# A change to a kernel

A Trainium2 kernel in Tile. Each change is traced through the code before it is run; then its result is given, and at the end why.

## The inputs

From the reference program:

~~~python
D_MODEL = 1024
BATCH = 1
SEQ = 256
DEPTH = 1
GRID_W = 64
CTX_LEN = 256
RMS_EPS = 1e-6
D_MIX = 2 * D_MODEL
HEAD_DIM = 64
SSD_WIDTH = D_MIX // 2
SSD_HEADS = SSD_WIDTH // HEAD_DIM
SSD_GROUPS = 4
SSD_HPG = SSD_HEADS // SSD_GROUPS
SSD_STATE = 128
SSD_CONV = 5
SSD_CHUNK = 128
SSD_CONV_DIM = SSD_WIDTH + 2 * SSD_GROUPS * SSD_STATE
HY_WIDTH = D_MIX - SSD_WIDTH
HY_HEADS = HY_WIDTH // HEAD_DIM
HY_ORDER = 2
HY_SHORT = 3
HY_EMB = 33
HY_BANDS = (HY_EMB - 1) // 2
HY_HIDDEN = 64
HY_TARGET = 1e-2
HY_FAST_DECAY = 0.3
HY_SLOW_DECAY = 1.5
HY_MAX_DECAY = math.log(HY_TARGET) / HY_FAST_DECAY
HY_MIN_DECAY = math.log(HY_TARGET) / HY_SLOW_DECAY
PEER_HEADS = 8
PEER_KEYS = 128
PEER_EXPERTS = PEER_KEYS * PEER_KEYS
PEER_TOPK = 16
PEER_DKEY = 256
PEER_BLOCK = 128
OFF_XBC = SSD_WIDTH
OFF_DT = OFF_XBC + SSD_CONV_DIM
OFF_HY = OFF_DT + 2 * SSD_HEADS
D_IN_PROJ = OFF_HY + (HY_ORDER + 1) * HY_WIDTH
DEPTH_2 = 2
CHUNK = 64
D_MIX_2 = D_MODEL
A_HEADS = 6
A_HEAD_DIM = 64
def setup_inputs(seed=0):
    out = dict(first_inputs(seed))
    for name, value in second_inputs(seed + 1).items():
        if name != "x":
            out[name + "_2"] = value
    return out
def setup_inputs(seed=0):
    import zlib
    import numpy as np
    out = dict(_drawn_inputs(seed))
    spreads = {}
    factors = {'ssd_d': 3.331,
     'ssd_norm': 3.019,
     'a_w_up_2': 7.981,
     'a_ln_b_2': 3.832,
     'a_v_down_2': 4.089,
     'a_v_up_2': 4.314,
     'c_ln_g_2': 3.414,
     'c_ln_b_2': 12.549}
    for name, (base, spread) in spreads.items():
        noise = np.random.default_rng([zlib.crc32(name.encode()), seed]).standard_normal(out[name].shape)
        drawn = base * np.exp(spread * noise) if base else spread * noise
        out[name] = jnp.asarray(drawn.astype(out[name].dtype))
    for name, factor in factors.items():
        out[name] = (out[name] * factor).astype(out[name].dtype)
    return out
~~~

## The kernel

This version passes the check below. Parts that the changes do not touch are left out, as marked.

~~~python
from contextlib import ExitStack
import math
import numpy as np
import concourse.bass as bass
import concourse.tile as tile
from concourse import mybir
F32 = mybir.dt.float32
F32R = mybir.dt.float32r
U32 = mybir.dt.uint32
I32 = mybir.dt.int32
AF = mybir.ActivationFunctionType
ALU = mybir.AluOpType
AX = mybir.AxisListType
PSUM = bass.MemoryType.PSUM
P = 128
T = 256
D = 1024
# ... lines 18 to 26 left out
    def __init__(self):
        self.parts, self.at, self.n = [], {}, 0
    def add(self, name, a):
        a = np.asarray(a, np.float32)
        self.at[name] = (self.n, a.shape[1])
# ... lines 32 to 34 left out
        return np.ascontiguousarray(np.concatenate(self.parts, axis=1))
# ... lines 36 to 42 left out
    tri = [np.eye(P), s <= t, s < t, s >= t, s > t, np.ones((P, P)),
           np.broadcast_to(s % 32 == 0, (P, P)), (s // 64) == (t // 64)]
# ... lines 45 to 49 left out
    rows = lambda a: a.reshape(-1, P, a.shape[1]).transpose(1, 0, 2).reshape(P, -1)
# ... lines 51 to 103 left out
    left = set(range(len(gens)))
# ... lines 105 to 114 left out
def blend(main, side, n_main, n_side):
    done = 0
    for i, _ in enumerate(main):
        while done < (i + 1) * n_side // n_main:
            next(side, None)
            done += 1
    for _ in side:
        pass
class Halves:
    def __init__(self, parts):
        self.parts = parts
    def __getitem__(self, at):
        rows, cols = at
# ... lines 128 to 130 left out
class K:
    def __init__(self, ctx, tc, ins, pk_at, rw_at, dbg=None):
        self.ctx, self.tc, self.nc, self.ins = ctx, tc, tc.nc, ins
        self.pk_at, self.rw_at = pk_at, rw_at
        self.dbg = dbg
        self.more, self.turn_f, self.turn_h = None, 0, 0
        pool = lambda **k: ctx.enter_context(tc.tile_pool(**k))
        self.const = pool(name="const", bufs=1)
        self.stream = pool(name="stream", bufs=1)
        self.small = pool(name="small", bufs=1)
        self.dram = pool(name="dram", bufs=1, space=bass.MemoryType.DRAM)
        nc = self.nc
        npk = ins["pk"].shape[1]
        self.pk_t = self.const.tile([P, npk], F32, name="pk_t")
        nc.sync.dma_start(self.pk_t, ins["pk"])
        self.tri_t = self.const.tile([P, 8 * P], F32, name="tri")
        nc.sync.dma_start(self.tri_t, ins["k_tri"])
        self.rows = self.const.tile([P, D], F32, name="rows")
        self.gains = iter(("mix_norm_g.0", "ffn_norm_g.0", "mix_norm_g.1", "ffn_norm_g.1"))
        self.eps = self.const.tile([P, 1], F32, name="eps")
        nc.vector.memset(self.eps, 1e-6)
        self.mhalf = self.const.tile([P, 4], F32, name="mhalf")
        nc.vector.memset(self.mhalf, -0.5)
    def tri(self, name):
        i = TRI[name]
        return self.tri_t[:, i * P:(i + 1) * P]
# ... lines 157 to 159 left out
    def row(self, name, i=0, n=None, parts=P):
        o, w = self.rw_at[name]
        n = w if n is None else n
        return self.ins["rw"][0:1, o + i:o + i + n].to_broadcast([parts, n])
    def next_gain(self):
        n = next(self.gains, None)
        if n is not None:
            self.nc.sync.dma_start(self.rows, self.row(n))
    def show(self, name, ap):
        if self.dbg is not None and name in self.dbg:
            self.nc.sync.dma_start(self.dbg[name], ap)
    def split(self, src, wh, wl):
        nc = self.nc
        nc.scalar.copy(wh, src)
        nc.vector.tensor_tensor(wl, src, wh.bitcast(F32), ALU.subtract)
    def piece(self, n=1024, name="w"):
        pool, bufs, tag = self.stream, 4, "wf"
        if self.more is not None:
            i = self.turn_f % (4 + self.more[1])
            if i * 4 // (4 + self.more[1]) == (i + 1) * 4 // (4 + self.more[1]):
# ... lines 180 to 188 stand in the diff
            i = self.turn_h % m
            if i * 2 // m == (i + 1) * 2 // m:
                n, pool, bufs, tag = 1024, self.more[0], self.more[2], "2"
        self.turn_h += 1
        hs, ls = [], []
        for i in range(1024 // n):
            hs.append(pool.tile([P, n], F32R, name=name + "h", tag="wh" + tag, bufs=bufs))
# ... lines 196 to 201 stand in the diff
        nc.tensor.matmul(out, lh, rl, start=False, stop=False)
        nc.tensor.matmul(out, ll, rh, start=False, stop=stop)
    def rows_product(self, po, blocks, first, last):
        for tb in range(2):
            ts_ = slice(tb * P, (tb + 1) * P)
            for i, (ah, al, wh, wl) in enumerate(blocks):
                for nh in range(2):
                    ns = slice(nh * 512, (nh + 1) * 512)
                    self.mm3(po[tb * 2 + nh], ah[:, ts_], al[:, ts_], wh[:, ns], wl[:, ns], first and i == 0, last and i == len(blocks) - 1)
# ... lines 211 to 215 left out
    def rstd(self, pst, groups, n, heads=1, eps=1e-6, floor=None):
        nc = self.nc
        c, ng = groups[0][0].shape[0], len(groups)
        ones = self.tri("one")[:c, 0:1] if heads == 1 else self.tri("b64")[:, 0:P:64]
        m = ng * 2 * heads
        pss = pst([P, 4], "pss")
        for g, terms in enumerate(groups):
            for t in range(2):
                o = (g * 2 + t) * heads
                for i, v in enumerate(terms):
                    nc.tensor.matmul(pss[:, o:o + heads], v[:, t * P:(t + 1) * P], ones, start=i == 0, stop=i == len(terms) - 1)
# ... lines 227 to 238 left out
                    nc.tensor.matmul(out[h * w:(h + 1) * w, g, t * P:(t + 1) * P], r[:, o:o + 1].to_broadcast([P, w]), self.tri("id"),
                                     start=True, stop=True)
# ... lines 241 to 263 left out
def transpose_blocks(k, pst, src, nblk, evac):
    nc = k.nc
    for b0 in range(0, nblk, 4):
        pt = pst([P, 4, P], "pt")
        for j in range(4):
            nc.tensor.transpose(pt[:, j, :], src[:, (b0 + j) * P:(b0 + j + 1) * P], k.tri("id"))
# ... lines 270 to 289 left out
        self.k, self.x_t = k, x_t
        nc, ins = k.nc, k.ins
# ... lines 292 to 325 left out
    def pst(self, shape, name, tag="m"):
        return self.ps.tile(shape, F32, name=name, tag=tag, bufs=2)
# ... lines 328 to 354 left out
        def evac(b0, pt):
            v = pt.rearrange("p b (g s r) -> p b s g r", g=4, s=2)[:, :, :, :, 0]
            nc.vector.tensor_reduce(m, v, AX.X, ALU.add)
            nc.vector.tensor_tensor(m, m, k.pk("b_mod", nb * 4, 4)[:, :, None].to_broadcast([P, 4, 2]), ALU.add)
# ... lines 359 to 365 left out
        nc.tensor.matmul(pb, k.tri("sel"), mp, start=True, stop=True)
# ... lines 367 to 378 left out
            def evac(b0, pt, b=b):
                nc.vector.tensor_copy(xnT[:, b0:b0 + 4, b * P:(b + 1) * P], pt)
# ... lines 381 to 397 left out
    def project(self, blk, cols, tag="pj"):
        k = self.k
        out = self.pst([P, 512], "pv", tag)[:, :cols]
        wh, wl = k.load_split(k.ins["w_in"][blk])
# ... lines 402 to 416 left out
        k, nc, pst = self.k, self.k.nc, self.pst
# ... lines 418 to 432 left out
            nc.tensor.transpose(pd4[:, b, :], dtT[:, b * P:(b + 1) * P], k.tri("id")[:32, :32])
# ... lines 434 to 445 left out
        pr = pst([16, 2, T], "pr")
# ... lines 447 to 458 left out
        for i, (c, dr, terms) in enumerate(self.combos):
# ... lines 460 to 463 left out
        for i, (c, dr, _) in enumerate(self.combos[:6]):
            nc.vector.tensor_tensor(wst[:, i, :], wst[:, i, :], dt[:, c, dr * 16:dr * 16 + 16], ALU.mult)
    def t4(self, shape, name):
        return self.s.tile(shape, F32, name=name, tag="t4", bufs=3)
    def t2(self, shape, name):
        return self.s.tile(shape, F32, name=name, tag="t2", bufs=6)
    def t1(self, shape, name):
        return self.s.tile(shape, F32, name=name, tag="t1", bufs=4)
    def ahead(self, shape, name, size):
        return self.s.tile(shape, F32, name=name, tag="p%d" % size, bufs=2)
# ... lines 474 to 492 left out
        k, nc, pst, dt, wst = self.k, self.k.nc, self.pst, self.dt, self.wst
        BT, xsT, CT, sz = self.pre
        bt = self.t2([P, 4, P], "bt")
        pt = pst([P, 4, P], "pbt")
        for b in range(4):
            nc.tensor.transpose(pt[:, b, :], BT.rearrange("p j t -> p (j t)")[:, b * P:(b + 1) * P], k.tri("id"))
# ... lines 499 to 504 left out
                    nc.tensor.transpose(pt[:, j, i, :], xsT[:, i].rearrange("p j t -> p (j t)")[:, (b + j) * P:(b + j + 1) * P], k.tri("id"))
# ... lines 506 to 547 left out
                    nc.tensor.matmul(pR[:, j], k.tri("id")[:16, h0 + j:h0 + j + 1].to_broadcast([16, P]), self.csr[:, dr, :], start=True, stop=True)
# ... lines 549 to 582 left out
        k, nc, ins, pst = self.k, self.k.nc, self.k.ins, self.pst
# ... lines 584 to 599 left out
        for nh in range(2):
# ... lines 601 to 642 left out
        k, nc, pst, dft = self.k, self.k.nc, self.pst, self.dft
        uT = self.pre
        cs = slice(g * 256, g * 256 + 256)
# ... lines 646 to 651 left out
                    nc.tensor.transpose(pt[:, tb, i], z[:, i, tb::2], k.tri("id"))
# ... lines 653 to 702 left out
            oh = self.w.tile([P, T], F32R, name="oh", tag="oh", bufs=2)
# ... lines 704 to 709 left out
        nc, x_t = self.k.nc, self.x_t
# ... lines 711 to 713 left out
                mx = self.w.tile([P, 512], F32, name="mx", tag="mp", bufs=2)
# ... lines 715 to 726 left out
NPAIR = sum(n * m for _, n, m in RUNS)
class Carve:
    def __init__(self, big, first, last):
        self.v = big[:, first:last].rearrange("p e t -> p (e t)")
        self.o, self.have, self.turn = 0, {}, {}
    def tile(self, shape, dtype, name, n=2):
        size = 1
        for x in shape[1:]:
            size *= x
        i = self.turn.get(name, 0)
        self.turn[name] = (i + 1) % n
        if (name, i) not in self.have:
            assert self.o + size <= self.v.shape[1]
            self.have[name, i] = self.o
            self.o += size
        o = self.have[name, i]
        v = self.v[:, o:o + size]
        if dtype != F32:
            v = v.bitcast(dtype)
        dims = " ".join("abcde"[:len(shape) - 1])
        return v.rearrange("p (%s) -> p %s" % (dims, dims), **dict(zip("abcde", shape[1:]))) if len(shape) > 2 else v
class Phase2:
    def __init__(self, k, x_t, s2, b2, g2):
        self.k, self.x_t = k, x_t
        nc, ins, tc = k.nc, k.ins, k.tc
        with tc.tile_pool(name="p2ps", bufs=1, space=PSUM) as self.ps, tc.tile_pool(name="p2w", bufs=1) as self.w:
            self.A = self.w.tile([P, P, T], F32, name="A")
            self.g4 = self.w.tile([P, 16, 4, 16], F32, name="g4")
            self.xs = k.dram.tile([P, 2, D], F32, name="xs")
            self.G = k.dram.tile([16, P, 2048], F32, name="G")
            nc.sync.dma_start(self.xs, x_t)
            with tc.tile_pool(name="p2t", bufs=1) as self.t:
                self.fh = self.t.tile([P, 8, T], F32R, name="fh")
                self.fl = self.t.tile([P, 8, T], F32R, name="fl")
                self.iota = self.t.tile([P, P], F32, name="iota")
                nc.sync.dma_start(self.iota, ins["k_iota"])
                self.norm(x_t, s2, b2)
                side = chain(self.select(), self.gates())
                for e in range(P):
                    for _ in range(4):
                        next(side, None)
                    self.up(e)
                for _ in side:
                    pass
                nc.sync.dma_start(self.g4, self.gate_rows(0, 4))
            with tc.tile_pool(name="p2g", bufs=1) as self.t:
                self.down()
            self.finish(g2)
    def pst(self, shape, name, tag="m"):
        return self.ps.tile(shape, F32, name=name, tag=tag, bufs={"pj": 2, "m": 2, "acc": 4}[tag])
# ... lines 777 to 785 left out
            def evac(b0, pt, b=b):
                h = k.stream.tile([P, 4, P], F32, name="hm", tag="wf", bufs=4)
                for j in range(4):
                    d = b0 + j
                    nc.vector.tensor_scalar(h[:, j], pt[:, j], s2[:, d:d + 1], b2[:, d:d + 1], ALU.mult, ALU.add)
                at = slice(b0, b0 + 4), slice(b * P, (b + 1) * P)
                k.split(h, self.fh[:, *at], self.fl[:, *at])
# ... lines 793 to 795 left out
        wh, wl = k.load_split(src)
# ... lines 797 to 848 left out
                    hot = t.tile([P, 16, NPAIR], F32, name="hot")
# ... lines 850 to 866 left out
            top = t.tile([P, 8], F32, name="top")
# ... lines 868 to 872 left out
            s = t.tile([P, 8], F32, name="gs")
# ... lines 874 to 880 left out
                nc.tensor.transpose(pt[:, j], v.rearrange("p h k -> p (h k)"), k.tri("id"))
# ... lines 882 to 886 left out
        rest = self.temps.tile([P, n], F32, name="rest%d" % n)
# ... lines 888 to 894 left out
        pu = self.pst([P, 512], "pu", "pj")[:, :T]
        self.product(k.ins["u"][e], pu)
        nc.scalar.activation(self.A[:, e], pu, AF.Gelu)
    def gates(self):
        k, nc, t = self.k, self.k.nc, self.t
        places = Carve(self.A, 112, P)
        for t0 in range(0, T, 4):
# ... lines 902 to 913 left out
            pg = self.pst([P, 4, P], "pg", "acc")
# ... lines 915 to 924 left out
        self.po = [self.pst([P, 512], "po%d" % i, "acc") for i in range(4)]
# ... lines 926 to 943 left out
    def finish(self, g2):
        k, nc, x_t = self.k, self.k.nc, self.x_t
        for tb in range(2):
# ... lines 947 to 949 left out
            for nh in range(2):
                ns = slice(nh * 512, (nh + 1) * 512)
# ... lines 952 to 959 left out
            fn = k.stream.tile([P, D], F32, name="fn", tag="wf", bufs=4)
            nc.sync.dma_start(fn, k.row("final_norm"))
            nc.vector.scalar_tensor_tensor(x_t[:, tb], y, r, fn, ALU.mult, ALU.mult)
SQ = math.exp(-0.5)
NH = 6
def constants_second():
    i = np.arange(P)
    out = {}
    lev = []
    for j in range(7):
        n = 1 << j
        m = (i[:, None] // (2 * n) == i[None, :] // (2 * n)) & (i[None, :] // n % 2 == 1) & (i[:, None] // n % 2 == 0)
        lev.append(m.astype(np.float32))
    out["k_lev"] = np.concatenate([lev[0].T] + lev, axis=1)
    rot = np.zeros((P, 32), np.float32)
    for j in range(16):
        rot[64 + 16 + j, j] = -1.0
        rot[64 + j, 16 + j] = 1.0
    inv = np.zeros((P, 1), np.float32)
    f = (10000.0 ** (-np.arange(0, 32, 2, dtype=np.float64) / 32)).astype(np.float32)
    inv[64:80, 0] = f
    inv[80:96, 0] = f
    out["k_rope"] = np.concatenate([rot, inv], axis=1)
    q = np.arange(P)[:, None]
# ... lines 984 to 989 stand in the diff
    add = lambda n, a: pk.add("%s.%d" % (n, l), a)
    for n in ("shift_mu", "a_a0", "a_k_k", "a_k_a", "a_ln_g", "a_ln_b", "b_q_norm_g",
              "b_kv_norm_g", "b_out_g", "c_ln_g", "c_ln_b", "c_out_g"):
        add(n, _cols(g(n)))
    add("a_r_k", _cols(g("a_r_k").reshape(-1)))
    add("b_q_head_g", _pad(g("b_q_head_g")[:, None]))
# ... lines 996 to 1003 left out
def host_second(x):
    out = {"positions": x["positions_2"], "a_v_up": x["a_v_up_2"][0]}
    kr = lambda w: np.concatenate([np.zeros((D, 64), np.float32), w[:, 1664:1696], np.zeros((D, 32), np.float32)], axis=1)
    for l in range(2):
        w = x["w_in_2"][l]
        out["w_in2.%d" % l] = _blocks(np.concatenate([w[:, :1664], kr(w), w[:, 1696:]], axis=1)).reshape(18, P, 1024)
        out["w_out2.%d" % l] = x["w_out_2"][l]
        out["a_up.%d" % l] = np.concatenate([x[n + "_2"][l] for n in ("a_w_up", "a_a_up", "a_g_up")], axis=0)
        out["w_uq.%d" % l] = np.ascontiguousarray(x["b_w_uq_2"][l].reshape(2, P, 576).transpose(1, 0, 2)).reshape(P, 1152)
        out["w_ukv.%d" % l] = np.ascontiguousarray(x["b_w_ukv_2"][l].reshape(P, 6, 2, 64).transpose(0, 2, 1, 3)).reshape(P, 768)
# ... lines 1014 to 1022 left out
class Phase3:
    def __init__(self, k, x_t, l, shared):
        self.k, self.x_t, self.l, self.sh = k, x_t, l, shared
        nc, ins, tc = k.nc, k.ins, k.tc
        with tc.tile_pool(name="p3w%d" % l, bufs=1) as self.w:
            self.hh = self.w.tile([P, 8, T], F32R, name="hh")
            self.hl = self.w.tile([P, 8, T], F32R, name="hl")
            with tc.tile_pool(name="p3ps%d" % l, bufs=1, space=PSUM) as self.ps, tc.tile_pool(name="p3m%d" % l, bufs=1) as self.m:
                self.oT = self.w.tile([P, 8, T], F32, name="oT")
                self.norm()
                self.rwkv_pre()
                self.done = set()
                pairs = chain(self.rwkv_pair(0, 0), self.rwkv_pair(2, 0))
                weave((pairs, 1), (self.rwkv_pair(1, 1), 0.6), (chain(self.mla(), self.gmlp()), 0.8), (self.out_proj(), 0.4))
    def pst(self, shape, name, tag="m"):
        return self.ps.tile(shape, F32, name=name, tag="a" if tag == "m" else tag, bufs=2)
    def pk(self, name, i=0, n=1, parts=P):
        return self.k.pk("%s.%d" % (name, self.l), i, n, parts)
    def t(self, shape, name, tag=None):
        return self.m.tile(shape, F32, name=name, tag=tag or name, bufs=1)
    def norm(self, rows_out=None):
        k, nc, gain = self.k, self.k.nc, self.k.rows
        for b in range(2):
# ... lines 1046 to 1052 left out
            def evac(b0, pt, b=b):
                at = slice(b0, b0 + 4), slice(b * P, (b + 1) * P)
                k.split(pt, self.hh[:, *at], self.hl[:, *at])
# ... lines 1056 to 1059 left out
    def product(self, src):
        k = self.k
        out = self.pst([P, 512], "pv", "pj")[:, :T]
        wh, wl = k.load_split(src)
# ... lines 1064 to 1071 left out
    def sums(self, tag, terms, ones, name="pn"):
# ... lines 1073 to 1079 left out
        pst = lambda shape, name: self.pst(shape, name, "a")
# ... lines 1081 to 1109 left out
    def rwkv_pair(self, b, slot):
        k, nc, l, sh = self.k, self.k.nc, self.l, self.sh
        t = lambda shape, name: self.m.tile(shape, F32, name=name, tag="%s_%d" % (name, slot))
        pst = lambda shape, name: self.pst(shape, name, "r%d" % slot)
        sums = lambda terms, ones: self.sums("r%d" % slot, terms, ones)
        lev, up, lo = sh["lev"], self.up, self.lo
        cs = slice(b * P, (b + 1) * P)
# ... lines 1117 to 1123 left out
        pg = pst([P, T], "pg")
# ... lines 1125 to 1131 left out
        pr = k.rstd(pst, [[sq]], 1.0, heads=2, floor=1e-24)
# ... lines 1133 to 1172 left out
        X, XT = t([P, 4, P], "X"), t([P, 4, P], "XT")
# ... lines 1174 to 1218 left out
                    nc.tensor.transpose(pt[:, i], s, k.tri("id"))
# ... lines 1220 to 1270 left out
        pst = lambda shape, name: self.pst(shape, name, "a")
# ... lines 1272 to 1322 left out
        pst = lambda shape, name: self.pst(shape, name, "a")
# ... lines 1324 to 1337 left out
        pr = k.rstd(pst, [[sq[:, 0]], [sq[:, 1]]], 96.0)
# ... lines 1339 to 1341 left out
        pr = pst([P, 2, T], "prot")
# ... lines 1343 to 1350 left out
        mx, sm = t([P, 2], "mx"), t([P, 2], "sm")
# ... lines 1352 to 1369 left out
        pt = pst([P, 2, 2, P], "ptp")
        for qb in range(2):
            for kb in range(qb + 1):
                nc.tensor.transpose(pt[:, qb, kb], p[:, qb, kb * P:(kb + 1) * P], k.tri("id"))
# ... lines 1374 to 1376 left out
        po = pst([P, 2, P], "po")
# ... lines 1378 to 1385 left out
        pst = lambda shape, name: self.pst(shape, name, "a")
# ... lines 1387 to 1437 left out
    def out_proj(self):
# ... lines 1439 to 1443 left out
        for b in order:
            while b == 2 and "pair2" not in self.done:
                yield
            oh = self.w.tile([P, T], F32R, name="oh", tag="oh", bufs=2)
# ... lines 1448 to 1454 left out
        for tb in range(2):
            for nh in range(2):
                ns = slice(nh * 512, (nh + 1) * 512)
                nc.vector.tensor_tensor(x_t[:, tb, ns], x_t[:, tb, ns], po[tb * 2 + nh], ALU.add)
def shared_second(k, pool):
# ... lines 1460 to 1467 left out
    at = pool.tile([P, 2, T], F32, name="attn")
# ... lines 1469 to 1473 left out
    cs = pool.tile([P, T], F32, name="cos")
# ... lines 1475 to 1489 left out
NE = 8
class Dense(Phase3):
    def __init__(self, k, x_t, l):
        self.k, self.x_t, self.l = k, x_t, l
        nc, tc, ins = k.nc, k.tc, k.ins
        with tc.tile_pool(name="p4w", bufs=1) as self.w, tc.tile_pool(name="p4ps", bufs=1, space=PSUM) as self.ps:
# ... lines 1496 to 1498 left out
            k.more = (self.w, 8, 5)
            po = [self.ps.tile([P, 512], F32, name="po%d" % i) for i in range(4)]
            last, blocks = None, []
            for f in range(23):
                if f < 22:
                    g = self.w.tile([P, T], F32, name="g", tag="g", bufs=2)
                    nc.scalar.activation(g, self.product(ins["d_gate"][f]), AF.Silu)
# ... lines 1506 to 1508 left out
                    k.split(g, ah, al)
                if last:
                    blocks.append((*last, *k.load_split(ins["d_down"][f - 1])))
                    if f != 21:
                        k.rows_product(po, blocks, f == 1, f == 22)
                        blocks = []
                last = ah, al
            for tb in range(2):
                for nh in range(2):
                    ns = slice(nh * 512, (nh + 1) * 512)
                    nc.vector.tensor_tensor(x_t[:, tb, ns], x_t[:, tb, ns], po[tb * 2 + nh], ALU.add)
            k.more = None
# ... lines 1521 to 1643 stand in the diff
        for b in range(2):
            nc.tensor.transpose(pt[:, b * P:(b + 1) * P], hot[:, b].bitcast(F32), k.tri("id"))
        nc.scalar.copy(hotT, pt)
# ... lines 1647 to 1663 stand in the diff
        pt = self.pst([P, 4, P], "pta")
        for i in range(4):
            nc.tensor.transpose(pt[:, i], x["a"][:, i * P:(i + 1) * P], k.tri("id"))
# ... lines 1667 to 1696 stand in the diff
        k = K(ctx, tc, ins, pk_at, rw_at)
        x_t = k.const.tile([P, 2, D], F32, name="x_t")
        f = Phase1(k, x_t)
        Phase2(k, x_t, f.s2, f.b2, f.g2)
        with tc.tile_pool(name="second", bufs=1) as pool:
            shared = shared_second(k, pool)
# ... lines 1703 to 1710 stand in the diff
        pack_second(x, l, pk, rw)
    arrays = {**host_first(x), **host_peer(x), **host_second(x), **constants(), **constants_peer(), **constants_second(),
              "pk": pk.array(), "rw": rw.array()}
    return {n: np.ascontiguousarray(a) for n, a in arrays.items()}, pk.at, rw.at
def kernel(**inputs):
    import concourse.bacc as bacc
    from concourse.bass_utils import run_bass_kernel_spmd
    arrays, pk_at, rw_at = host_arrays({n: np.asarray(a) for n, a in inputs.items()})
    nc = bacc.Bacc("TRN2", target_bir_lowering=False, num_devices=1)
    ins = {n: nc.dram_tensor("in_%s_dram" % n.replace(".", "_"), a.shape, mybir.dt.from_np(a.dtype), kind="ExternalInput").ap()
           for n, a in arrays.items()}
    out = nc.dram_tensor("out_0_dram", (T, D), F32, kind="ExternalOutput").ap()
    with tile.TileContext(nc) as tc:
        program(tc, ins, out, pk_at, rw_at)
    r = run_bass_kernel_spmd(nc, [{"in_%s_dram" % n.replace(".", "_"): a for n, a in arrays.items()}], core_ids=[0])
    return r.results[0]["out_0_dram"].reshape(1, T, D)
~~~

## The check

Each version is built for the chip and then run in the instruction-level simulator with its race detector on. The run must end, and the outputs must be finite and agree with the reference within bounds. A version can fail by a data race, a semaphore race, a deadlock, NaN or inf, wrong values, a read of memory that it has not written, or a refusal by the build. The simulator fills memory that was never written with NaN and refuses most reads of bytes that still belong to an earlier tile. Tile gives a tile its slot at its first write; tiles of one tag take their slots in the order in which the code first writes them, while other ready work may be reordered; a deadlock over slots is found when the kernel is built.

## Change 1, to the kernel above

~~~diff
--- before.py
+++ after.py
@@ -180,9 +180,11 @@
                 pool, bufs, tag = self.more[0], self.more[1], "wf2"
         self.turn_f += 1
         return pool.tile([P, n], F32, name=name + "f", tag=tag, bufs=bufs)
-    def load_split(self, dram, name="w"):
+    def load(self, dram, name="w"):
         wf = self.piece(1024, name)
         self.nc.sync.dma_start(wf, dram)
+        return wf
+    def halves(self, wf, name="w"):
         n, pool, bufs, tag = 512, self.stream, 4, ""
         if self.more is not None:
             m = 2 + self.more[2]
@@ -196,6 +198,8 @@
             ls.append(pool.tile([P, n], F32R, name=name + "l", tag="wl" + tag, bufs=bufs))
             self.split(wf[:, i * n:(i + 1) * n], hs[i], ls[i])
         return Halves(hs), Halves(ls)
+    def load_split(self, dram, name="w"):
+        return self.halves(self.load(dram, name), name)
     def mm3(self, out, lh, ll, rh, rl, start, stop):
         nc = self.nc
         nc.tensor.matmul(out, lh, rh, start=start, stop=False)
@@ -984,6 +988,9 @@
     kk = np.arange(T)[None, :]
     m = [np.where(kk // 64 <= (b * P + q) // 64, 0.0, -1e30) for b in range(2)]
     out["k_attn"] = np.concatenate(m, axis=1).astype(np.float32)
+    j = np.arange(P)
+    rows = [j, j % 32] + [np.where(j // 32 % 2 == h, j % 32, -4096) for h in range(2)]
+    out["k_rows"] = np.ascontiguousarray(np.broadcast_to(np.concatenate(rows).astype(np.float32), (P, 4 * P)))
     return out
 def pack_second(x, l, pk, rw):
     g = lambda n: x[n + "_2"][l]
@@ -1521,123 +1528,155 @@
     def pst(self, shape, name, tag="m"):
         return self.ps.tile(shape, F32, name=name, tag=tag, bufs=2)
 class Moe(Phase3):
-    def __init__(self, k, x_t, l):
+    ROWS = (128, 160, 128, 128, 128, 32, 32, 32)
+    def __init__(self, k, x_t, l, out):
         self.k, self.x_t, self.l = k, x_t, l
         nc, tc, ins = k.nc, k.tc, k.ins
         with tc.tile_pool(name="p5w", bufs=1) as self.w, tc.tile_pool(name="p5ps", bufs=1, space=PSUM) as self.ps:
             w = self.w
-            self.iota = w.tile([P, P], F32, name="iota")
-            nc.sync.dma_start(self.iota, ins["k_iota"])
+            self.iota = w.tile([P, 4, P], F32, name="iota")
+            nc.sync.dma_start(self.iota, ins["k_rows"].rearrange("p (n t) -> p n t", n=4))
             self.rh = w.tile([P, 2, D], F32R, name="rh")
             self.rl = w.tile([P, 2, D], F32R, name="rl")
             with tc.tile_pool(name="p5s", bufs=1) as more:
-                k.more = (more, 8, 5)
+                k.more = (more, 10, 4)
                 with tc.tile_pool(name="p5r", bufs=1) as r:
                     self.hh = r.tile([P, 8, T], F32R, name="hh")
                     self.hl = r.tile([P, 8, T], F32R, name="hl")
                     self.norm(lambda b, xn: k.split(xn, self.rh[:, b], self.rl[:, b]))
-                    self.route()
+                    self.route(r)
                 with tc.tile_pool(name="p5e", bufs=1) as self.e:
-                    self.rounds(range(NE), 2, self.pos)
-                    more = [nc.values_load(self.flag[0:1, e:e + 1], min_val=0, max_val=1) for e in range(NE)]
-                    for e in range(NE):
-                        with tc.If(more[e] > 0):
-                            self.second_round(e)
+                    store = lambda: nc.sync.dma_start(out.rearrange("(b p) d -> p b d", p=P), x_t)
+                    self.all_rows()
+                    store()
+                    over = nc.values_load(self.flag[0:1, NE:NE + 1], min_val=0, max_val=1)
+                    with tc.If(over > 0):
+                        each = [nc.values_load(self.flag[0:1, s:s + 1], min_val=0, max_val=1) for s in range(NE)]
+                        for s in range(NE):
+                            with tc.If(each[s] > 0):
+                                self.second_round(s)
+                        store()
                 k.more = None
     def pst(self, shape, name, tag="m"):
-        return self.ps.tile(shape, F32, name=name, tag=tag, bufs={"gu": 4, "m": 2, "dn": 2}[tag])
-    def route(self):
+        return self.ps.tile(shape, F32, name=name, tag=tag, bufs={"gu": 2, "dn": 2, "sg": 2, "m": 1, "x": 1}[tag])
+    def route(self, r):
         k, nc, w = self.k, self.k.nc, self.w
-        rf = w.tile([P, 8, NE], F32, name="rf")
+        rf = r.tile([P, 8, NE], F32, name="rf")
         nc.sync.dma_start(rf, k.ins["router"].rearrange("p (d e) -> p d e", d=8))
-        rH, rL = w.tile([P, 8, NE], F32R, name="rH"), w.tile([P, 8, NE], F32R, name="rL")
+        rH, rL = r.tile([P, 8, NE], F32R, name="rH"), r.tile([P, 8, NE], F32R, name="rL")
         k.split(rf, rH, rL)
-        self.sel = sel = w.tile([P, 2, NE], F32, name="sel")
-        self.gf = gf = w.tile([P, 2, NE], F32, name="gf")
+        io = self.iota[:, 0, :NE]
+        by = r.tile([P, 7, NE], F32, name="by")
         for b in range(2):
             pl = self.pst([P, NE], "pl")
             ts_ = slice(b * P, (b + 1) * P)
             for d in range(8):
                 k.mm3(pl, self.hh[:, d, ts_], self.hl[:, d, ts_], rH[:, d], rL[:, d], d == 0, d == 7)
-            lg = w.tile([P, NE], F32, name="lg", tag="lg", bufs=2)
+            lg = r.tile([P, NE], F32, name="lg", tag="lg", bufs=2)
             nc.vector.tensor_copy(lg, pl)
-            top = w.tile([P, 8], F32, name="top", tag="top", bufs=2)
-            ix = w.tile([P, 8], U32, name="ix", tag="ix", bufs=2)
-            ixf = w.tile([P, 8], F32, name="ixf", tag="ixf", bufs=2)
+            top = r.tile([P, 8], F32, name="top", tag="top", bufs=2)
+            ix = r.tile([P, 8], U32, name="ix", tag="ix", bufs=2)
+            ixf = r.tile([P, 8], F32, name="ixf", tag="ixf", bufs=2)
             nc.vector.max(top, lg)
             nc.vector.max_index(ix, top, lg)
             nc.vector.tensor_copy(ixf, ix)
-            g = w.tile([P, 2], F32, name="g2", tag="g2", bufs=2)
-            d = w.tile([P, 1], F32, name="gd", tag="gd", bufs=2)
+            g = r.tile([P, 2], F32, name="g2", tag="g2", bufs=2)
+            d = r.tile([P, 1], F32, name="gd", tag="gd", bufs=2)
             nc.vector.tensor_tensor(d, top[:, 1:2], top[:, 0:1], ALU.subtract)
             nc.scalar.activation(d, d, AF.Exp)
             nc.vector.tensor_scalar(g[:, 0:1], d, 1.0, None, ALU.add)
             nc.vector.reciprocal(g[:, 0:1], g[:, 0:1])
             nc.vector.tensor_tensor(g[:, 1:2], d, g[:, 0:1], ALU.mult)
-            io = self.iota[:, :NE]
-            oh = w.tile([P, 2, NE], F32, name="oh2", tag="oh2", bufs=2)
+            oh = r.tile([P, 2, NE], F32, name="oh2", tag="oh2", bufs=2)
             for i in range(2):
                 nc.vector.tensor_scalar(oh[:, i], io, ixf[:, i:i + 1], None, ALU.is_equal)
-            nc.vector.tensor_tensor(sel[:, b], oh[:, 0], oh[:, 1], ALU.add)
-            nc.vector.tensor_scalar(gf[:, b], oh[:, 0], g[:, 0:1], None, ALU.mult)
-            nc.vector.scalar_tensor_tensor(gf[:, b], oh[:, 1], g[:, 1:2], gf[:, b], ALU.mult, ALU.add)
+            nc.vector.tensor_tensor(by[:, 2 + b], oh[:, 0], oh[:, 1], ALU.add)
+            nc.vector.tensor_scalar(by[:, 4 + b], oh[:, 0], g[:, 0:1], None, ALU.mult)
+            nc.vector.scalar_tensor_tensor(by[:, 4 + b], oh[:, 1], g[:, 1:2], by[:, 4 + b], ALU.mult, ALU.add)
+        sel = by[:, 2:4]
         pp = self.pst([P, 3, NE], "pp")
         nc.tensor.matmul(pp[:, 0], k.tri("lt"), sel[:, 0], start=True, stop=True)
         nc.tensor.matmul(pp[:, 1], k.tri("one"), sel[:, 0], start=True, stop=False)
         nc.tensor.matmul(pp[:, 1], k.tri("lt"), sel[:, 1], start=False, stop=True)
         for b in range(2):
             nc.tensor.matmul(pp[:, 2], k.tri("one"), sel[:, b], start=b == 0, stop=b == 1)
-        self.pos = w.tile([P, 2, NE], F32, name="pos")
-        nc.vector.tensor_copy(self.pos, pp[:, :2])
-        self.flag = w.tile([P, NE], I32, name="flag")
-        nc.vector.tensor_scalar(self.flag, pp[:, 2], float(P), None, ALU.is_gt)
-    def one_hot(self, dst, e, b, pos):
-        self.k.nc.vector.tensor_scalar(dst, self.iota, pos[:, b, e:e + 1], self.sel[:, b, e:e + 1], ALU.is_equal, ALU.mult)
-    def gather(self, e0, n, pos):
+        nc.vector.tensor_copy(by[:, 0:2], pp[:, :2])
+        nc.vector.tensor_copy(by[:, 6], pp[:, 2])
+        key = r.tile([P, NE], F32, name="key")
+        nc.vector.scalar_tensor_tensor(key, by[:, 6], 8.0, io, ALU.mult, ALU.subtract)
+        nc.vector.tensor_scalar(key[:, 0:1], key[:, 0:1], 8192.0, None, ALU.add)
+        top = r.tile([P, 8], F32, name="ktop")
+        self.ix = ix = w.tile([P, 8], U32, name="kix")
+        ixf = r.tile([P, 8], F32, name="kixf")
+        nc.vector.max(top, key)
+        nc.vector.max_index(ix, top, key)
+        nc.vector.tensor_copy(ixf, ix)
+        oh = r.tile([P, NE, NE], F32, name="koh")
+        nc.vector.tensor_tensor(oh, io[:, None, :].to_broadcast([P, NE, NE]), ixf[:, :, None].to_broadcast([P, NE, NE]), ALU.is_equal)
+        pr = r.tile([P, 7, NE, NE], F32, name="kpr")
+        nc.vector.tensor_tensor(pr, oh[:, None].to_broadcast([P, 7, NE, NE]), by[:, :, None, :].to_broadcast([P, 7, NE, NE]), ALU.mult)
+        slots = w.tile([P, 7, NE], F32, name="slots")
+        nc.vector.tensor_reduce(slots, pr, AX.X, ALU.add)
+        self.pos, self.sel, self.gf = slots[:, 0:2], slots[:, 2:4], slots[:, 4:6]
+        self.flag = w.tile([P, NE + 1], I32, name="flag")
+        left = r.tile([P, NE + 1], F32, name="left")
+        for s, e in ((0, 1), (1, 2), (2, 5), (5, NE)):
+            nc.vector.tensor_scalar(left[:, s:e], slots[:, 6, s:e], float(self.ROWS[s]), None, ALU.is_gt)
+        nc.vector.tensor_reduce(left[:, NE:], left[:, :NE], AX.X, ALU.max)
+        nc.vector.tensor_copy(self.flag, left)
+        self.posx = w.tile([P, 2], F32, name="posx")
+        nc.vector.tensor_scalar(self.posx, self.pos[:, :, 1], -128.0, None, ALU.add)
+        self.index = [0] + [nc.values_load(ix[0:1, s:s + 1], engines=[mybir.EngineType.SP], min_val=0, max_val=NE - 1) for s in range(1, NE)]
+    def weights(self, name, s, *at):
+        i = self.index[s]
+        src = self.k.ins[name]
+        if isinstance(i, int):
+            return src[(i, *at)]
+        return src[(bass.ds(i, 1), *at)].rearrange("o p n -> (o p) n")
+    def place(self, s, b):
+        return (self.posx[:, b:b + 1], self.sel[:, b, 1:2]) if s < 0 else (self.pos[:, b, s:s + 1], self.sel[:, b, s:s + 1])
+    def one_hot(self, dst, kind, s, b, n=P):
+        pos, sel = self.place(s, b)
+        self.k.nc.vector.tensor_scalar(dst, self.iota[:, kind, :n], pos, sel, ALU.is_equal, ALU.mult)
+    def gather(self, hot, evac):
+        nc = self.k.nc
+        n = hot.shape[2]
+        for i, d0 in enumerate(range(0, 8, 4 // n)):
+            px = self.pst([P, 4 // n, n, P], "px", "mx"[i % 2])
+            for j in range(4 // n):
+                terms = [(src, b) for b in range(2) for src in (self.rh, self.rl)]
+                for t, (src, b) in enumerate(terms):
+                    nc.tensor.matmul(px[:, j].rearrange("p e s -> p (e s)"), src[:, b, (d0 + j) * P:(d0 + j + 1) * P],
+                                     hot[:, b].rearrange("p e s -> p (e s)"), start=t == 0, stop=t == 3)
+            evac(slice(d0, d0 + 4 // n), px)
+    def hots(self, n):
+        return self.e.tile([P, 2, 2, P], F32R, name="hot", tag="hot", bufs=1)[:, :, :n]
+    def gather_pair(self, s0):
+        k, e_ = self.k, self.e
+        hot = self.hots(2)
+        for b in range(2):
+            for i in range(2):
+                self.one_hot(hot[:, b, i], 0, s0 + i, b)
+        xh = e_.tile([P, 8, 2, P], F32R, name="xh", tag="xh", bufs=1)
+        xl = e_.tile([P, 8, 2, P], F32R, name="xl", tag="xl", bufs=1)
+        self.gather(hot, lambda at, px: k.split(px, xh[:, at], xl[:, at]))
+        return [self.unit(s0 + i, hot[:, :, i], xh[:, :, i], xl[:, :, i]) for i in range(2)]
+    def gather_third(self):
         k, nc, e_ = self.k, self.k.nc, self.e
-        hot = e_.tile([P, 2, n, P], F32R, name="hot", tag="hot", bufs=2)
+        hot = self.hots(2)
         for b in range(2):
-            for i in range(n):
-                self.one_hot(hot[:, b, i], e0 + i, b, pos)
-        xh = e_.tile([P, 8, n, P], F32R, name="xh", tag="xh", bufs=2)
-        xl = e_.tile([P, 8, n, P], F32R, name="xl", tag="xl", bufs=2)
-        for src, dst, eng in ((self.rh, xh, nc.scalar.copy), (self.rl, xl, nc.vector.tensor_copy)):
-            for d0 in range(0, 8, 4 // n):
-                px = self.pst([P, 4 // n, n, P], "px")
-                for j in range(4 // n):
-                    d = d0 + j
-                    for b in range(2):
-                        nc.tensor.matmul(px[:, j].rearrange("p e s -> p (e s)"), src[:, b, d * P:(d + 1) * P],
-                                         hot[:, b].rearrange("p e s -> p (e s)"), start=b == 0, stop=b == 1)
-                eng(dst[:, d0:d0 + 4 // n], px)
-        return hot, xh, xl
-    def second_round(self, e):
-        k, nc, e_ = self.k, self.k.nc, self.e
-        posk = e_.tile([P, 2, NE], F32, name="posk", tag="posk", bufs=2)
-        nc.vector.tensor_scalar(posk, self.pos, float(-P), None, ALU.add)
-        self.rounds([e], 1, posk)
-    def rounds(self, experts, n, pos):
-        last, rows = None, self.gather(experts[0], n, pos)
-        for i, e in enumerate(experts):
-            if i % n == 0 and i:
-                rows = after
-            x = self.expert(e, *(v[:, :, i % n] for v in rows))
-            for c in range(7):
-                pg = self.hidden("m_gate", x, c)
-                if last:
-                    self.turn(last)
-                pu = self.hidden("m_up", x, c)
-                a = self.e.tile([P, 512], F32, name="a", tag="a", bufs=2)
-                self.k.nc.scalar.activation(a, pg, AF.Silu)
-                self.k.nc.vector.tensor_tensor(a, a, pu, ALU.mult)
-                if last:
-                    self.out(last)
-                last = dict(x, a=a, c=c)
-                if c == 0 and i % n == n - 1 and i + 1 < len(experts):
-                    after = self.gather(e + 1, n, pos)
-        self.turn(last)
-        self.out(last)
-    def expert(self, e, hot, xh, xl):
+            for i, s in enumerate((-1, 5, 6, 7)):
+                self.one_hot(hot[:, b, 0, 32 * i:32 * i + 32], 0, s, b, 32)
+            self.one_hot(hot[:, b, 1], 0, 2, b)
+        self.z = e_.tile([P, 8, P], F32, name="xz")
+        xh = e_.tile([P, 8, P], F32R, name="xh1", tag="xh1", bufs=1)
+        xl = e_.tile([P, 8, P], F32R, name="xl1", tag="xl1", bufs=1)
+        def evac(at, px):
+            nc.scalar.copy(self.z[:, at], px[:, :, 0])
+            k.split(px[:, :, 1], xh[:, at], xl[:, at])
+        self.gather(hot, evac)
+        return self.unit(2, hot[:, :, 1], xh, xl)
+    def unit(self, s, hot, xh, xl):
         k, nc, e_ = self.k, self.k.nc, self.e
         hotT = e_.tile([P, T], F32R, name="hotT", tag="hotT", bufs=3)
         pt = self.pst([P, T], "pt")
@@ -1647,17 +1686,116 @@
         pgs = self.pst([P, NE], "pgs")
         for b in range(2):
             nc.tensor.matmul(pgs, hot[:, b].bitcast(F32), self.gf[:, b], start=b == 0, stop=b == 1)
-        gs = e_.tile([P, 1], F32, name="gs", tag="gs", bufs=3)
-        nc.vector.tensor_copy(gs, pgs[:, e:e + 1])
-        return dict(e=e, xh=xh, xl=xl, hotT=hotT, gs=gs)
-    def hidden(self, name, x, c):
-        k = self.k
+        gs = e_.tile([P, 1], F32, name="gs", tag="gs", bufs=4)
+        nc.vector.tensor_copy(gs, pgs[:, s:s + 1])
+        return dict(s=s, xh=xh, xl=xl, hotT=hotT, gs=gs)
+    def unit32(self, s):
+        k, nc, e_ = self.k, self.k.nc, self.e
+        hot = e_.tile([P, 2, 2, P], F32, name="hot32", tag="hot32", bufs=1)
+        hotT = e_.tile([P, 2, T], F32R, name="hotT32", tag="hotT32", bufs=2)
+        pt = self.pst([P, 2, T], "pt32")
+        for b in range(2):
+            for h in range(2):
+                self.one_hot(hot[:, b, h], 2 + h, s, b)
+                nc.tensor.transpose(pt[:, h, b * P:(b + 1) * P], hot[:, b, h], k.tri("id"))
+        nc.scalar.copy(hotT, pt)
+        pgs = self.pst([P, NE], "pgs32")
+        for i in range(4):
+            nc.tensor.matmul(pgs, hot[:, i // 2, i % 2], self.gf[:, i // 2], start=i == 0, stop=i == 3)
+        gs = e_.tile([P, 1], F32, name="gs32", tag="gs32", bufs=2)
+        c = max(s, 0) or 1
+        nc.vector.tensor_copy(gs, pgs[:, c:c + 1])
+        return dict(s=s, hotT=hotT, gs=gs)
+    def scatter(self, x, y, rows, banks="mx"):
+        k, nc, e_ = self.k, self.k.nc, self.e
+        nc.vector.tensor_scalar(y, y, x["gs"], None, ALU.mult)
+        yh = e_.tile([P, 512], F32R, name="yh", tag="yh", bufs=1)
+        yl = e_.tile([P, 512], F32R, name="yl", tag="yl", bufs=1)
+        k.split(y, yh, yl)
+        for i, (hotT, ns) in enumerate(rows):
+            for b in range(2):
+                po = self.pst([P, 512], "po", banks[b])
+                nc.tensor.matmul(po, hotT[:, b * P:(b + 1) * P], yh, start=True, stop=False)
+                nc.tensor.matmul(po, hotT[:, b * P:(b + 1) * P], yl, start=False, stop=True)
+                xo = self.x_t[:, b, ns]
+                nc.vector.tensor_tensor(xo, xo, po, ALU.add)
+    def all_rows(self):
+        units = self.gather_pair(0)
+        def slots():
+            nonlocal units
+            yield from self.big(units[0])
+            third = self.third
+            yield from self.big(units[1], self.unit32(-1))
+            pair = None
+            for i, _ in enumerate(self.big(third)):
+                if i == 8:
+                    pair = self.gather_pair(3)
+                yield
+            for x in pair:
+                yield from self.big(x)
+        def side():
+            for s in (5, 6, 7):
+                yield from self.small(s)
+        main, rest = slots(), side()
+        for _ in range(4):
+            next(main)
+        self.third = self.gather_third()
+        blend(main, rest, 5 * 21 - 6, 3 * 23)
+    def second_round(self, s):
+        k, nc, e_ = self.k, self.k.nc, self.e
+        keep = self.pos
+        pos = e_.tile([P, 2, NE], F32, name="posk", tag="posk", bufs=1)
+        nc.vector.tensor_scalar(pos, keep, float(-self.ROWS[s]), None, ALU.add)
+        self.pos = pos
+        hot = self.hots(1)
+        for b in range(2):
+            self.one_hot(hot[:, b, 0], 0, s, b)
+        xh = e_.tile([P, 8, P], F32R, name="xh1", tag="xh1", bufs=1)
+        xl = e_.tile([P, 8, P], F32R, name="xl1", tag="xl1", bufs=1)
+        self.gather(hot, lambda at, px: k.split(px[:, :, 0], xh[:, at], xl[:, at]))
+        for _ in self.big(self.unit(s, hot[:, :, 0], xh, xl)):
+            pass
+        self.pos = keep
+    def big(self, x, more=None):
+        nc, e_ = self.k.nc, self.e
+        last = None
+        for c in range(7):
+            px = self.pst([P, 2, P], "pwx", "x") if more else None
+            pg = self.hidden("m_gate", x, c, px and px[:, 0])
+            yield
+            if last:
+                self.turn(last)
+            pu = self.hidden("m_up", x, c, px and px[:, 1])
+            yield
+            a = e_.tile([P, 512], F32, name="a", tag="a", bufs=2)
+            nc.scalar.activation(a, pg, AF.Silu)
+            nc.vector.tensor_tensor(a, a, pu, ALU.mult)
+            ax = None
+            if more:
+                ax = e_.tile([P, P], F32, name="ax", tag="ax", bufs=1)
+                nc.scalar.activation(ax, px[:, 0], AF.Silu)
+                nc.vector.tensor_tensor(ax, ax, px[:, 1], ALU.mult)
+            if last:
+                self.out(last, more)
+                yield
+            last = dict(x, a=a, ax=ax, c=c)
+        self.turn(last)
+        self.out(last, more)
+        yield
+    def hidden(self, name, x, c, px):
+        k, nc = self.k, self.k.nc
         pw = self.pst([P, 512], "pw", "gu")
         for q in range(4):
-            wh, wl = k.load_split(k.ins[name][x["e"], c, q])
+            wf = k.load(self.weights(name, x["s"], c, q))
+            wh, wl = k.halves(wf)
             for i in range(2):
                 d, ns = 2 * q + i, slice(i * 512, (i + 1) * 512)
                 k.mm3(pw, x["xh"][:, d], x["xl"][:, d], wh[:, ns], wl[:, ns], d == 0, d == 7)
+            if px is not None:
+                for d in (2 * q, 2 * q + 1):
+                    for g in range(4):
+                        o = d % 2 * 512 + g * P
+                        nc.tensor.matmul(px[32 * g:32 * g + 32], self.z[:, d, 0:32], wf[:, o:o + P], start=d == 0, stop=d == 7)
         return pw
     def turn(self, x):
         k, nc, e_ = self.k, self.k.nc, self.e
@@ -1667,30 +1805,85 @@
         x["ah"] = e_.tile([P, 4, P], F32R, name="ah", tag="ah", bufs=2)
         x["al"] = e_.tile([P, 4, P], F32R, name="al", tag="al", bufs=2)
         k.split(pt, x["ah"], x["al"])
-    def out(self, x):
+        if x["ax"] is not None:
+            pt = self.pst([P, P], "ptx")
+            nc.tensor.transpose(pt, x["ax"], k.tri("id"))
+            x["aT"] = e_.tile([P, P], F32, name="axT", tag="axT", bufs=1)
+            nc.vector.tensor_copy(x["aT"], pt)
+    def out(self, x, more):
         k, nc, e_ = self.k, self.k.nc, self.e
-        if x["c"] == 0:
+        c = x["c"]
+        if c == 0:
             self.pd = [self.pst([P, 512], "pd%d" % i, "dn") for i in range(2)]
+        wfs = []
         for i in range(4):
-            f = 4 * x["c"] + i
-            wh, wl = k.load_split(k.ins["m_down"][x["e"], f])
+            f = 4 * c + i
+            wfs.append(k.load(self.weights("m_down", x["s"], f)))
+            wh, wl = k.halves(wfs[i])
             for nh in range(2):
                 ns = slice(nh * 512, (nh + 1) * 512)
                 k.mm3(self.pd[nh], x["ah"][:, i], x["al"][:, i], wh[:, ns], wl[:, ns], f == 0, f == 27)
-        if x["c"] < 6:
+        if more:
+            pd = self.pst([P, 512], "pdx", "x")
+            self.down32(pd, wfs, [x["aT"][:, 32 * i:32 * i + 32] for i in range(4)], True, True)
+            if c == 0:
+                more["y"] = e_.tile([P, 512], F32, name="yx")
+                nc.vector.tensor_copy(more["y"], pd)
+            else:
+                nc.vector.tensor_tensor(more["y"], more["y"], pd, ALU.add)
+        if c < 6:
             return
         for nh in range(2):
             y = e_.tile([P, 512], F32, name="y", tag="y", bufs=1)
-            nc.vector.tensor_scalar(y, self.pd[nh], x["gs"], None, ALU.mult)
-            yh = e_.tile([P, 512], F32R, name="yh", tag="yh", bufs=2)
-            yl = e_.tile([P, 512], F32R, name="yl", tag="yl", bufs=2)
-            k.split(y, yh, yl)
-            for b in range(2):
-                po = self.pst([P, 512], "po")
-                nc.tensor.matmul(po, x["hotT"][:, b * P:(b + 1) * P], yh, start=True, stop=False)
-                nc.tensor.matmul(po, x["hotT"][:, b * P:(b + 1) * P], yl, start=False, stop=True)
-                xo = self.x_t[:, b, nh * 512:(nh + 1) * 512]
-                nc.vector.tensor_tensor(xo, xo, po, ALU.add)
+            nc.scalar.copy(y, self.pd[nh])
+            self.scatter(x, y, [(x["hotT"], slice(nh * 512, (nh + 1) * 512))])
+        if more:
+            self.scatter32(more)
+    def down32(self, pd, wfs, rows, first, last):
+        nc = self.k.nc
+        for i in (0, 2):
+            for j in range(2):
+                for nh in range(2):
+                    o = 64 * j + 32 * nh
+                    nc.tensor.matmul(pd[o:o + 32], rows[i + j], wfs[i + j][:, nh * 512:(nh + 1) * 512], start=first and i == 0, stop=last and i == 2)
+    def scatter32(self, x):
+        self.scatter(x, x["y"], [(x["hotT"][:, nh], slice(nh * 512, (nh + 1) * 512)) for nh in range(2)], "mm")
+    def small(self, s):
+        k, nc, e_ = self.k, self.k.nc, self.e
+        x = self.unit32(s)
+        cols = slice(32 * (s - 4), 32 * (s - 4) + 32)
+        for h in range(2):
+            cs = range(4 * h, min(4 * h + 4, 7))
+            n = 32 * len(cs)
+            ps = []
+            for name in ("m_gate", "m_up"):
+                ps.append(self.pst([P, 512], "ps", "sg"))
+                for q in range(4):
+                    wfs = [k.load(self.weights(name, s, c, q)) for c in cs]
+                    for i in range(2):
+                        d = 2 * q + i
+                        for g, wf in enumerate(wfs):
+                            nc.tensor.matmul(ps[-1][32 * g:32 * g + 32], self.z[:, d, cols], wf[:, i * 512:(i + 1) * 512], start=d == 0, stop=d == 7)
+                    yield
+            a = e_.tile([P, 512], F32, name="as", tag="as", bufs=1)
+            nc.scalar.activation(a[:n], ps[0][:n], AF.Silu)
+            nc.vector.tensor_tensor(a[:n], a[:n], ps[1][:n], ALU.mult)
+            pt = self.pst([P, 4, P], "pts")
+            for i in range(4):
+                nc.tensor.transpose(pt[:, i, :n], a[:n, i * P:(i + 1) * P], k.tri("id")[:n, :n])
+            aT = e_.tile([P, 4, P], F32, name="asT", tag="asT", bufs=1)
+            nc.scalar.copy(aT[:, :, :n], pt[:, :, :n])
+            pd = self.pst([P, 512], "pds", "sg")
+            for g, c in enumerate(cs):
+                wfs = [k.load(self.weights("m_down", s, 4 * c + i)) for i in range(4)]
+                self.down32(pd, wfs, [aT[:, i, 32 * g:32 * g + 32] for i in range(4)], g == 0, c == cs[-1])
+                yield
+            if h == 0:
+                x["y"] = e_.tile([P, 512], F32, name="ys", tag="ys", bufs=1)
+                nc.vector.tensor_copy(x["y"], pd)
+            else:
+                nc.vector.tensor_tensor(x["y"], x["y"], pd, ALU.add)
+        self.scatter32(x)
 def program(tc, ins, out, pk_at, rw_at):
     nc = tc.nc
     with ExitStack() as ctx:
@@ -1703,8 +1896,7 @@
             Phase3(k, x_t, 0, shared)
             Dense(k, x_t, 0)
             Phase3(k, x_t, 1, shared)
-        Moe(k, x_t, 1)
-        nc.sync.dma_start(out.rearrange("(b p) d -> p b d", p=P), x_t)
+        Moe(k, x_t, 1, out)
 def host_arrays(x):
     pk, rw = pack_first(x)
     for l in range(2):
~~~

### Trace

1. Hunks in order.
- `load_split` becomes `load` (tag wf/wf2) plus `halves` (tags wh/wl).
- `constants_second` gains `k_rows`, [128, 512].
- `Moe.__init__`: `ROWS`, `iota` [P,4,P], `k.more = (more, 10, 4)`, an output store, then a nested `tc.If` with a second store.
- `pst`: tags gu 2, dn 2, sg 2, m 1, x 1.
- `route`: temporaries move to `r`; experts are sorted into slots by `key`, `koh`, `kpr`; `index` registers are loaded on SP.
- New: `weights`, `gather*`, `unit32`, `scatter`, `all_rows`, `big`, `down32`, `small`. The final store leaves `program`.

2. PSUM. 2+2+2+1+1 = 8 banks. The largest tiles are `pt32` [P,2,256], `px` 4×128 and `po` 512, each 2048 bytes. Eight of eight banks fit.

3. Sorting. `key = count*8 - io`, with 8192 added to expert 0. Counts are at most 256, so keys are at most 2048 otherwise. They are distinct, and slot 0 is always expert 0, agreeing with `self.index = [0] + ...`. `koh[p,s,e]` is e == ix[s]. `kpr` multiplies by `by[:, :, None, :]`, with free pattern 7×8×8: three free dims, and the Trainium skill's page on DVE scalar operands gives `tensor_tensor` 3-D patterns. Are all seven rows of `by` written? `2 + b`, `4 + b`, `by[:, 0:2]` and `by[:, 6]` cover rows 0 to 6. Closed there.

4. Do the reads outlive pool `r`? `kix`, `slots`, `flag` and `posx` are in `w`, and only those are kept. `left` is written in [0,1), [1,2), [2,5), [5,8), then column 8, before the copy to `flag`.

5. Capacity. Slot 1 covers positions 0..127 by kind 0 and 128..159 by `posx` on the 32-row path; its overflow round subtracts 160. Slots 5..7 cover 32, then 128 more. The sixth largest count is at most 85 once slot 0 is set aside (the fifth of the other seven is at most 102), below 160. Slot 0 reaches 256. No pick is lost.

6. The 32-row layout. `gather_third` puts (-1, 5, 6, 7) at columns 0, 32, 64, 96; `small(5)` takes `32 * (s - 4)` = 32. In `hidden`, o = d%2*512 + g*128 and output rows are 32g, so `ax` row 32g+r is hidden block g. After transposition, `aT[:, 32i:32i+32]` is block i. `down32` writes o = 64j + 32nh: even blocks at 0 and 32, odd at 64 and 96. Kind 2+h keeps j%32 where j//32%2 == h, so scattering with `hotT[:, nh]` sums partitions 32nh and 64+32nh. In `small`, chunks 0..3 and then 4..6 give n = 128 and 96; the identity is cut to `[:n, :n]` and aT is read only below n. Gate column for s=-1: `max(s, 0) or 1` = 1.

7. Written bits. Could a start flag erase a neighbour's open sum? `px[:, 0]` and `px[:, 1]` share a bank. All eight gate steps finish before up's first start; the PSUM page says start clears bits, not data, so gate's values remain. The g outputs are in separate quadrants, which that page calls independent. In `down32` each quadrant starts once, at i == 0 with `first`, then accumulates over i = 2 and later g. In `gather`, group j ends (t == 3) before j+1 starts. All rows have K = 128, so there are no differing row tiles.

8. Slots of bufs=1 PSUM tags across yields. `pwx` on x lives from gate to the `ax` multiply, over two yields. Between them main runs `turn`, on m. Side can run `unit32`, `pts`, `scatter32`; the last uses "mm", never x. `pdx` comes after `px[:, 1]` was read. Between the yields of `slots`, the `gather` calls on "mx" come at main step 4 (in `units[0]`, no more) and at i == 8 of third (no more), so x is free. sg: two `ps`, both consumed by `as`, then `pds`. dn: both `pd` are held until c == 6, and the next big writes them only later.

9. SBUF tags. xh bufs=1: pair 3 is written after `big(units[1])` is wholly issued. hotT 3: units 0, 1 and third; then third, 3, 4. hotT32 2: small(5) and -1; small(6) starts at side step 23, when 5 is done; -1 ends near main step 38, side step 26; small(7) starts at 46. `yh`, `yl` and `hot32` are consumed without a yield. `wfs` hold four pieces among 14, with no yield inside. Generator counts: big 2 + 6*3 + 1 = 21, small 12 + 11 = 23. The remaining main has 101 steps against 99 stated, which only exhausts side early. `self.third` is set before `slots` reads it, since 4 < 21.

10. Space in bytes. Const without pk: 4096+4096+8192+128 = 16512. Stream 32768. more 40960+32768 = 73728. w 18784. e: hot 2048, xh/xl 16384, xz 4096, xh1/xl1 8192, hotT 3072, hot32 2048, hotT32 4096, a 4096, ax/axT 1024, ah/al 8192, y/yh/yl/yx/ys 10240, as/asT 4096, small ones 256 = 67840. Sum 209632. The SBUF page leaves about 208 KiB, so about 3,200 bytes remain for `pk_t` and whatever `small` holds. pk's width is in omitted lines; fewer than 800 columns would fit, and the vectors named fill columns of 128, so a few hundred look likely. Not fully closable.

11. Operands. `split` from `px` gives VectorE one PSUM input. Outputs at partitions 32, 64 and 96 are legal column tiles. z with wf is F32 with F32; hotT32 with yh is F32R with F32R. The indexed loads are all on `nc.sync`, the engine the registers are on. The rearrange "o p n -> (o p) n" merges a size-1 dim; whether the builder accepts it is not printed.

12. Two stores to `out`. Is their order fixed? `second_round` writes x_t, which must wait for the first store's read to complete, and the second store reads x_t after that write. `over` is the maximum of the flags, so at least one round runs when the second store does. Ordered through x_t.

13. `norm` under m = 1: its transposes go one `pt` at a time in the printed part; some lines are omitted. `pl`, `pp`, `pt` and `pgs` are each evacuated before the next.

14. Weighing. No certain fault emerges. Residual risks are the narrow SBUF margin, the dynamic access pattern and nested If, then a hang over single-buffered m. The riskiest new access is `px` on tag x held over yields; `scatter32` passing "mm" closes it. The forecast is a pass.

Verdict before the run: it passes the check (chance of passing: 77 in 100).

### Result

The version passed the check. It also gave the right result on a Trainium2 chip.

## Why change 1 passed

A near version deadlocked:

~~~text
DeadlockException: Deadlock detected!
Tile hot32_27711 (needed by I-27714, InstTensorScalarPtr from kernel.py::1640) is waiting for a slot of tag 'hot32' (without tag= or offset=, a tile's tag is its name) of pool 'p5e' (bufs=1); all of that tag's slots are held by hot32_25173.
Tile po_25161 (needed by I-25162, InstMatmult from kernel.py::1718) is waiting for a slot of tag 'x' of pool 'p5ps' (bufs=1); all of that tag's slots are held by pwx_25065.
[cut]
~~~

From that version to this one:

~~~diff
--- before.py
+++ after.py
@@ -990,5 +990,5 @@
     out["k_attn"] = np.concatenate(m, axis=1).astype(np.float32)
     j = np.arange(P)
-    rows = [j, j % 32] + [np.where(j // 32 % 2 == h, j % 32, -1) for h in range(2)]
+    rows = [j, j % 32] + [np.where(j // 32 % 2 == h, j % 32, -4096) for h in range(2)]
     out["k_rows"] = np.ascontiguousarray(np.broadcast_to(np.concatenate(rows).astype(np.float32), (P, 4 * P)))
     return out
@@ -1700,5 +1700,5 @@
                 nc.tensor.transpose(pt[:, h, b * P:(b + 1) * P], hot[:, b, h], k.tri("id"))
         nc.scalar.copy(hotT, pt)
-        pgs = self.pst([P, NE], "pgs32", "x")
+        pgs = self.pst([P, NE], "pgs32")
         for i in range(4):
             nc.tensor.matmul(pgs, hot[:, i // 2, i % 2], self.gf[:, i // 2], start=i == 0, stop=i == 3)
@@ -1707,5 +1707,5 @@
         nc.vector.tensor_copy(gs, pgs[:, c:c + 1])
         return dict(s=s, hotT=hotT, gs=gs)
-    def scatter(self, x, y, rows):
+    def scatter(self, x, y, rows, banks="mx"):
         k, nc, e_ = self.k, self.k.nc, self.e
         nc.vector.tensor_scalar(y, y, x["gs"], None, ALU.mult)
@@ -1715,5 +1715,5 @@
         for i, (hotT, ns) in enumerate(rows):
             for b in range(2):
-                po = self.pst([P, 512], "po", "mx"[b])
+                po = self.pst([P, 512], "po", banks[b])
                 nc.tensor.matmul(po, hotT[:, b * P:(b + 1) * P], yh, start=True, stop=False)
                 nc.tensor.matmul(po, hotT[:, b * P:(b + 1) * P], yl, start=False, stop=True)
@@ -1848,5 +1848,5 @@
                     nc.tensor.matmul(pd[o:o + 32], rows[i + j], wfs[i + j][:, nh * 512:(nh + 1) * 512], start=first and i == 0, stop=last and i == 2)
     def scatter32(self, x):
-        self.scatter(x, x["y"], [(x["hotT"][:, nh], slice(nh * 512, (nh + 1) * 512)) for nh in range(2)])
+        self.scatter(x, x["y"], [(x["hotT"][:, nh], slice(nh * 512, (nh + 1) * 512)) for nh in range(2)], "mm")
     def small(self, s):
         k, nc, e_ = self.k, self.k.nc, self.e
~~~

PSUM tag `x` has one slot, and `big` with `more` holds `pwx` in it from the gate half, across two yields, until the `ax` multiply. Any side work needing `x` in that window would wait for it.

The window is hit. `small` yields 12 + 11 = 23 times, so the 24th side call runs the `scatter32` of `small(5)`, then the `unit32` of `small(6)`. `blend` makes that call once 35*69//99 = 24, after main step 4 + 35 = 39. That is step 18 of the second `big`: c = 6, gate done, up not yet issued.

In the near version that `scatter32` took its second `po` from `"mx"[b]`, hence "po_25161 ... tag 'x' ... held by pwx_25065". The matmul on `po` waits for the slot that `pwx` holds until the `ax` multiply, and likely neither advances. `pgs32` also sat on `x`, so `hot32_25173` (likely of `small(6)`) was never released, and `hot32_27711` waits.

Here `scatter32` passes `"mm"` and `pgs32` defaults to `m`. The waiting rule is in the message; the tags and order are in the code.

The third difference guards values: the token at position 127 of slot 1 has `posx` = 127 - 128 = -1, which would match a -1 filler in `k_rows`. -4096 cannot match. The effect of -1 was not run.

The trace in hindsight. Step 8 decided it: it found `pwx` open over two yields and closed it with `scatter32` on "mm", though it never computed that the collision really falls there.

Step 9, "small(6) starts at side step 23, when 5 is done": loose. After 23 side steps `small(5)` still owes its `scatter32`; the 24th call runs it and then starts `small(6)`, so the order on which the step relies holds.

Step 7, "All rows have K = 128": false. In the second half of `small`, n is 96, so its transposes have K = 96; they still start at partition 0.

Step 5, "The sixth largest count is at most 85 once slot 0 is set aside": true, but not the bound for slot 5. Slot 5 is the fifth of the other seven, at most 512//5 = 102, as the step's parenthesis says; 160 covers it.

Step 6 never tested the filler against negative `posx`.

Steps 10, 11 and 13 rested on pk's unseen width, builder behaviour and omitted lines. The pass settles that the build fits and accepts the indexed pattern, and that no slot deadlock arises.

To carry over. When interleaved generators share a single-buffered PSUM tag, compute which yield of one coincides with each allocation of the other, and check that no allocation of that tag falls while its tile is open. When a position is shifted below zero, check that the filler of the comparison row lies outside the shifted range.
